# A change to a kernel

A Trainium2 kernel in raw Bass. Each change is traced through the code before it is run; then its result is given, and at the end why.

## The inputs

From the reference program:

~~~python
D_MODEL = 1024
BATCH = 1
SEQ = 512
DEPTH = 2
DEC_BATCH = 8
DEC_SEQ = 16
PAST_LEN = 1024
CHUNK = 64
N_MIXERS = 2
N_ATTN = (DEPTH + 1) // 2
N_GMLP = DEPTH // 2
N_HEADS = 8
HEAD_DIM = D_MODEL // N_HEADS
N_KV_HEADS = 2
ROPE_FRAC_DIV = 4
ROPE_THETA = 500000.0
N_IDX_HEADS = 8
IDX_DIM = 64
TOPK_MAX = 256
Q_BLOCK = 128
O_Q = N_HEADS * HEAD_DIM
O_K = O_Q + N_KV_HEADS * HEAD_DIM
O_V = O_K + N_KV_HEADS * HEAD_DIM
O_QI = O_V + N_IDX_HEADS * IDX_DIM
O_KI = O_QI + IDX_DIM
ATTN_PROJ = O_KI + N_IDX_HEADS
D_GM = D_MODEL
GM_GROUPS = 8
GM_CHUNK = 128
D_FF = 2816
CONV_W = 3
PLE_DIM = 256
EPS = 1e-6
NEG_INF = -1e30
kernel_name = 'hybrid_dsa_gmlp_streaming_step'
_drawn_inputs = setup_inputs
def setup_inputs(seed: int = 0) -> dict:
    key = jax.random.key(seed)
    ks = jax.random.split(key, 32)
    f32 = jnp.float32
    def nrm(k, shape, scale):
        return jax.random.normal(k, shape, f32) * scale
    def gain(k, shape):
        return 1.0 + 0.05 * jax.random.normal(k, shape, f32)
    return {
        'x_prompt': nrm(ks[0], (BATCH, SEQ, D_MODEL), 1.0),
        'x_sample': nrm(ks[1], (DEC_BATCH, DEC_SEQ, D_MODEL), 1.0),
        'cache_k': nrm(ks[2], (N_ATTN, DEC_BATCH, PAST_LEN, N_KV_HEADS, HEAD_DIM), 1.0),
        'cache_v': nrm(ks[3], (N_ATTN, DEC_BATCH, PAST_LEN, N_KV_HEADS, HEAD_DIM), 1.0),
        'cache_kidx': nrm(ks[4], (N_ATTN, DEC_BATCH, PAST_LEN, IDX_DIM), 1.0),
        'state_ffn_conv': nrm(ks[5], (DEPTH, DEC_BATCH, CONV_W - 1, 2 * D_FF), 1.0),
        'p_prompt': nrm(ks[6], (DEPTH, BATCH, SEQ, PLE_DIM), 1.0),
        'p_sample': nrm(ks[7], (DEPTH, DEC_BATCH, DEC_SEQ, PLE_DIM), 1.0),
        'norm_mix': gain(ks[8], (DEPTH, D_MODEL)),
        'attn_w_in': nrm(ks[9], (N_ATTN, D_MODEL, ATTN_PROJ), D_MODEL ** -0.5),
        'attn_q_norm': gain(ks[10], (N_ATTN, HEAD_DIM)),
        'attn_k_norm': gain(ks[11], (N_ATTN, HEAD_DIM)),
        'attn_w_out': nrm(ks[12], (N_ATTN, N_HEADS * HEAD_DIM, D_MODEL), (N_HEADS * HEAD_DIM) ** -0.5),
        'gmlp_w_in': nrm(ks[13], (N_GMLP, D_MODEL, 2 * D_GM), D_MODEL ** -0.5),
        'gmlp_v_norm': gain(ks[14], (N_GMLP, D_GM)),
        'gmlp_w_spatial': nrm(ks[15], (N_GMLP, GM_GROUPS, GM_CHUNK, GM_CHUNK), GM_CHUNK ** -0.5),
        'gmlp_b_spatial': gain(ks[16], (N_GMLP, GM_GROUPS, GM_CHUNK)),
        'gmlp_w_out': nrm(ks[17], (N_GMLP, D_GM, D_MODEL), D_GM ** -0.5),
        'norm_ffn': gain(ks[18], (DEPTH, D_MODEL)),
        'ffn_w_up': nrm(ks[19], (DEPTH, D_MODEL, 2 * D_FF), D_MODEL ** -0.5),
        'ffn_conv_w': nrm(ks[20], (DEPTH, CONV_W, 2 * D_FF), CONV_W ** -0.5),
        'ffn_conv_b': nrm(ks[21], (DEPTH, 2 * D_FF), 0.01),
        'ffn_w_down': nrm(ks[22], (DEPTH, D_FF, D_MODEL), D_FF ** -0.5),
        'norm_ple': gain(ks[23], (DEPTH, D_MODEL)),
        'ple_w_gate': nrm(ks[24], (DEPTH, D_MODEL, D_MODEL), D_MODEL ** -0.5),
        'ple_w_proj': nrm(ks[25], (DEPTH, PLE_DIM, D_MODEL), PLE_DIM ** -0.5),
    }
def setup_inputs(seed=0):
    import zlib
    import numpy as np
    out = dict(_drawn_inputs(seed))
    spreads = {}
    factors = {'attn_q_norm': 6.177, 'ffn_conv_b': 6.374, 'norm_ple': 5.291, 'gmlp_b_spatial': 2.678}
    for name, (base, spread) in spreads.items():
        noise = np.random.default_rng([zlib.crc32(name.encode()), seed]).standard_normal(out[name].shape)
        drawn = base * np.exp(spread * noise) if base else spread * noise
        out[name] = __import__('jax').numpy.asarray(drawn.astype(out[name].dtype))
    for name, factor in factors.items():
        out[name] = (out[name] * factor).astype(out[name].dtype)
    return out
~~~

## The kernel

This version passes the check below. Parts that the changes do not touch are left out, as marked.

~~~python
from contextlib import ExitStack
import concourse.bass as bass
from concourse import mybir
F32, F32R, BF16 = mybir.dt.float32, mybir.dt.float32r, mybir.dt.bfloat16
ACT = mybir.ActivationFunctionType
ALU = mybir.AluOpType
AX = mybir.AxisListType.X
P = 128
D = 1024
KC = D // P
TP, NB, TQ = 512, 8, 16
TS = NB * TQ
T = TP + TS
TT = T // P
PAST = 1024
KEYS = PAST + TQ
H, G, R = 8, 2, 4
HI = 8
# ... lines 19 to 28 stand in the diff
TAKEN = -3e38
TOPK_P, TOPK_S = 128, 256
KV = 3
WIDE_ROUNDS = 10
BITS = {4: 5, 5: 6, 6: 6, 7: 6, 8: 2}
LATE_BITS = 6
ZQ, ZK, ZV, ZQI, ZKI, ZW, ZEND = 0, 1024, 1280, 1536, 2048, 2112, 2120
PADW = 2 + TP + NB * (2 + TQ) + 16
# ... lines 37 to 56 stand in the diff
WKI = ZEND - ZKI
WIDTH = [D if k == PC else WKI if (name, i) == ("qkv", KI) else WU for name, i, k in UNITS]
OFFSET = [0]
# ... lines 60 to 63 left out
def bass_hybrid_step(nc, weights, xT_in, pT_in, gains_in, qkgain_in, rope_in, ident_in, onehot_in, qeq_in,
                     keyT_in, val_in, kidxT_in, pastT_in, convw_in, vgain_in, spat_in, spat_s_in, sbias_in,
                     yT_out, k_out, v_out, ki_out, gv_out, conv_out):
    with ExitStack() as ctx:
        def sb(name, shape, dt=F32, stack=ctx):
            return stack.enter_context(nc.sbuf_tensor(name, shape, dt))
        def sem(name):
            return ctx.enter_context(nc.semaphore(name))
        with ExitStack() as ix:
# ... lines 73 to 79 left out
            found = sb("found", [P, 8], F32, ix)
            guess = sb("guess", [P, 2], mybir.dt.int32, ix)
        xT = sb("xT", [P, KC, T])
# ... lines 83 to 92 stand in the diff
        ones = sb("ones", [P, P])
        eps = sb("eps", [P, 1])
# ... lines 95 to 100 left out
        at = ExitStack()
# ... lines 102 to 122 left out
        score_p = [None] + [sb(f"score_p{j}", [P, (j + 1) * P], F32, pj) for j in range(1, 4)]
        relu_p = [sb(f"relu_p{i}", [P, TP], F32, pj) for i in range(2)]
# ... lines 125 to 158 stand in the diff
            p_lo = sb("p_lo", [P, PC, T], F32R, pl)
            gate = sb("gate", [P, 2, T], F32, pl)
        with ExitStack() as gm:
# ... lines 162 to 174 stand in the diff
            return slots_lo[u >= BASE["attn_out"]][u % 2]
# ... lines 176 to 199 stand in the diff
        norm_keys = [(s, n) for s in NORMS for n in range(KC)]
# ... lines 201 to 280 left out
        cc = [(l, c) for l in range(2) for c in range(FC)]
        s_past = sem("s_past")
        pads, n_pads = sem("pads"), counts(cc)
        tail, n_tail = sem("tail"), counts(cc)
        s_tails = sem("s_tails")
        conv0, n_conv0 = sem("conv0"), counts(cj)
# ... lines 287 to 293 stand in the diff
        p_hi_ready, n_p_hi_ready = sem("p_hi_ready"), counts(range(2))
# ... lines 295 to 301 left out
        def halves(ap):
            return ap.rearrange("p (a t) -> p a t", a=2)
        def seqs(ap):
            return ap.rearrange("p (b q) -> p b q", b=NB)
        def f32(ap):
            return ap.bitcast(F32)
        def padded(ap, n):
            return ap[:, TP:TP + n * (TQ + 2)].rearrange("p (i e) -> p i e", e=TQ + 2)[:, :, 0:2]
        def chunks(width, size=512):
            return [(c, min(size, width - c)) for c in range(0, width, size)]
        def after_projection(eng):
            eng.wait_ge(free_act, n_free_act[LAST["qkv"], 1])
            eng.wait_ge(turned_out, len(n_turned_out))
            eng.wait_ge(s_kout, 32)
        def lower_part(eng, u):
# ... lines 317 to 323 stand in the diff
                if u >= 2:
                    lower_part(sp, u - 2)
                n = OFFSET[u + 1] - OFFSET[u]
                sp.dma_start(w_raw[u % 2][:, 0:n // P],
                             weights[OFFSET[u]:OFFSET[u + 1]].rearrange("(p c) -> p c", p=P)).then_inc(w_loaded[u % 2], 16)
            half = KC // 2 * WU
# ... lines 330 to 511 left out
                    scores(s + 1)
# ... lines 513 to 519 stand in the diff
                elif u >= 1:
                    pe.wait_ge(free_dve, n_free_dve[u - 1, j])
            def product_b(u, hi, lo, split, ready=None):
                K = UNITS[u][2]
                wh = w_hi(u)[:, 0:K * WU].rearrange("p (k c) -> p k c", k=K)
                wl = w_lo(u)[:, 0:K * WU].rearrange("p (k c) -> p k c", k=K)
                lower_part(pe, u)
                def part(j, ks):
                    for k in ks:
                        if ready and j == 0:
                            ready(k)
                        for n, (w, x) in enumerate(((wh, hi), (wh, lo), (wl, hi))):
                            for bank, t0, t1 in ((0, 0, split), (1, split, T)):
                                last = pe.matmul(psum[:, 2 * j + bank, 0:t1 - t0], w[:, k, P * j:P * j + P],
# ... lines 534 to 549 stand in the diff
                wl = w_lo(u)[:, 0:KC * w].rearrange("p (k c) -> p k c", k=KC)
                if u:
                    lower_part(pe, u)
                for j, tiles in enumerate((range(4), (4,))):
                    free(u, j)
                    if ready and j == 0:
                        for k in range(KC):
# ... lines 557 to 561 left out
                            for t in tiles:
                                out = psum[:, t // 2, WU * (t % 2):WU * (t % 2) + w]
                                for n, (x, ww) in enumerate(((hi, wh), (hi, wl), (lo, wh))):
                                    last = pe.matmul(out, x[:, k, P * t:P * t + P], ww[:, k, :],
                                                     start=(k == 0 and n == 0 and t % 2 == 0),
                                                     stop=(k == KC - 1 and n == 2 and t % 2 == 1),
                                                     skip_group_check=True)
# ... lines 569 to 684 left out
            def operand(stage):
                return lambda k: pe.wait_ge(op_lo, n_op_lo[stage, k])
# ... lines 687 to 696 left out
            for l in range(2):
                if l:
                    for i in range(4):
                        product_a(FIRST["gmlp_v"] + i, g_hi, g_lo, operand("mix1") if i == 0 else None)
                    for i in range(4):
# ... lines 702 to 714 stand in the diff
                    product_b(FIRST[f"ple{l}"] + 1 + i, a_hi, a_lo, T // 2, operand(f"ple{l}") if i == 0 else None)
        def index_act(act):
            for n, item in enumerate(idx_order):
                kind, a, c = item
# ... lines 719 to 829 left out
        def _(act):
            act.dma_start(gains[:, :, :], gains_in).then_inc(s_gain, 16)
            act.wait_ge(s_const_pool, 2)
            act.activation(warm[:, :], eps[:, :], ACT.Copy)
            def split_hi(u):
                if u >= NU:
# ... lines 836 to 844 stand in the diff
            def square_x(norm, n):
                k = norm_keys.index((norm, n))
                if k >= 2:
                    act.wait_ge(summed, n_summed[norm_keys[k - 2]])
# ... lines 849 to 855 stand in the diff
                act.activation(rcol[:, 1, :], rcol[:, 0, :], ACT.Sqrt).then_inc(col_rms, 1)
# ... lines 857 to 961 left out
            act.wait_ge(product, n_product[LAST["attn_out"], 1])
            for n in range(KC):
                operand_hi("ffn0", n, a_hi, xT[:, n, :], 1)
                if n == 1:
                    act.wait_ge(free_dve, n_free_dve[LAST["attn_out"], 1])
                    square_x("ffn0", KC - 1)
# ... lines 968 to 977 stand in the diff
                        act.wait_ge(pads, n_pads[l, c])
# ... lines 979 to 1007 stand in the diff
                                operand_hi(f"ple{l}", n, a_hi, xT[:, n, :], 2 if l == 0 else 5)
                def take_proj(n):
                    act.wait_ge(product, n_product[FIRST[f"ple{l}"], n])
                    act.activation(halves(proj[:, n, :]), bank2(n % 2, T // 2), ACT.Copy).then_inc(proj_ready, 1)
# ... lines 1012 to 1030 left out
        def padded16(ap):
            return ap[:, TP + 2 - 2:TP + NB * (TQ + 2)].rearrange("p (b e) -> p b e", e=TQ + 2)[:, :, 2:TQ + 2]
# ... lines 1033 to 1098 left out
        def _(dve):
            links = [0]
            def link(ins):
                links[0] += 1
                ins.then_inc(chain, 1)
                dve.wait_ge(chain, links[0])
            def split_lo(u):
# ... lines 1106 to 1114 stand in the diff
                                         in1=f32(hi[:, n, :]), op0=ALU.mult, op1=ALU.subtract).then_inc(op_lo, 1)
            def inverse_col(norm):
                dve.wait_ge(col_sum, n_col_sum[norm])
                dve.tensor_scalar(rcol[:, 0, :], psum[:, 5, 0:TT], 1.0 / D, EPS, ALU.mult, ALU.add).then_inc(col_ms, 1)
                dve.wait_ge(col_rms, n_col_rms[norm])
                link(dve.reciprocal(rcol[:, 2, :], rcol[:, 1, :]))
                link(dve.tensor_tensor(rcol[:, 3, :], rcol[:, 2, :], rcol[:, 2, :], ALU.mult))
                link(dve.tensor_tensor(rcol[:, 3, :], rcol[:, 3, :], rcol[:, 0, :], ALU.mult))
                link(dve.tensor_scalar(rcol[:, 3, :], rcol[:, 3, :], -0.5, 1.5, ALU.mult, ALU.add))
# ... lines 1124 to 1130 stand in the diff
                    dve.tensor_copy(square_sum[:, :], square[:, 0, :]).then_inc(summed, 1)
                else:
                    dve.wait_ge(summed, n_summed["mix0", n - 1])
                    dve.tensor_tensor(square_sum[:, :], square_sum[:, :], square[:, n % 2, :], ALU.add).then_inc(summed, 1)
            dve.wait_ge(s_gain, 16)
            for n in range(KC):
# ... lines 1137 to 1140 left out
                if n == 0:
                    dve.wait_ge(w0_hi, 1)
# ... lines 1143 to 1149 stand in the diff
            add_square(KC - 2)
            add_square(KC - 1)
            def rotate(zz, heads, width, half, tab, tables=None):
# ... lines 1153 to 1155 left out
                tmp = [zs[:, :, m * 64:m * 64 + n].rearrange("p t (h d) -> p t h d", d=half) for m in range(4)]
# ... lines 1157 to 1266 left out
            def add_product(u, j, n):
                dve.wait_ge(product, n_product[u, j])
                xn = halves(xT[:, n, :])
                dve.tensor_tensor(xn, bank2(j, T // 2), xn, ALU.add).then_inc(free_dve, 1)
# ... lines 1271 to 1276 left out
            for l in range(2):
                if l:
# ... lines 1279 to 1289 left out
                    for i in range(4):
                        u = FIRST["gmlp_u"] + i
                        split_lo(u + 1)
                        for j in range(2):
# ... lines 1294 to 1309 left out
                            dve.tensor_tensor(u_act[:, :], u_act[:, :], mixed[:, :], ALU.mult).then_inc(gated, 1)
                            operand_lo("gate", n, a_hi, a_lo, u_act[:, :])
                    for i in range(4):
                        split_lo(FIRST["gmlp_out"] + i + 1)
                        for j in range(2):
# ... lines 1315 to 1325 stand in the diff
                        if c >= 2:
                            dve.wait_ge(tail, n_tail[l, c - 2])
                        dve.wait_ge(pads, n_pads[l, c])
                        for j in range(2):
                            dve.wait_ge(product, n_product[u, j])
# ... lines 1331 to 1336 stand in the diff
                            link(dve.scalar_tensor_tensor(out=co[j][:, :], in0=ci[j][:, 1:1 + CW], scalar=convw[:, l, ch, 1:2],
# ... lines 1338 to 1362 stand in the diff
                split_lo(FIRST[f"ple{l}"] + 1)
                inverse_row(f"ple{l}")
                for i in range(4):
                    u = FIRST[f"ple{l}"] + 1 + i
                    split_lo(u + 1)
                    for j in range(2):
                        dve.wait_ge(product, n_product[u, j])
# ... lines 1370 to 1400 left out
        def _(pool):
# ... lines 1402 to 1404 left out
            def add_squares(norm):
                for n in range(KC):
# ... lines 1407 to 1410 left out
                    if n == 0:
# ... lines 1412 to 1417 left out
                        ins = pool.tensor_copy(square_sum[:, :], square[:, k % 2, :])
                    else:
                        ins = pool.tensor_tensor(square_sum[:, :], square_sum[:, :], square[:, k % 2, :], ALU.add)
# ... lines 1421 to 1428 left out
            pool.wait_ge(squared, n_squared["mix0", KC - 1])
# ... lines 1430 to 1436 stand in the diff
            pool.dma_start(ki_out[0:TP].rearrange("(t p) c -> p t c", p=P), z[KI % 2][:, 0:4, 0:DI]).then_inc(s_kiout, 16)
            pool.dma_start(ki_out[TP:T], z[KI % 2][:, 4, 0:DI]).then_inc(s_kiout, 16)
            pool.wait_ge(turned_out, n_turned_out[KI, 0])
            for b in range(NB):
                if b >= 2:
                    pool.wait_ge(idx_ready, n_idx_ready["s", b - 2, 2])
                pool.tensor_copy(kidx_b[b % 2][:, PAST:KEYS], kiT[:, TP + TQ * b:TP + TQ * b + TQ]).then_inc(kidx_new, 1)
# ... lines 1444 to 1488 left out
def kernel(**inputs):
# ... lines 1490 to 1528 left out
    for half, r in ((16, 32), (8, 16)):
# ... lines 1530 to 1540 left out
    spat = a["gmlp_w_spatial"][0].transpose(2, 0, 1)
# ... lines 1542 to 1571 left out
    for name, x in data.items():
# ... lines 1573 to 1576 left out
        args.append(nc.dram_tensor(f"in_{name}", x.shape, _mybir.dt.from_np(x.dtype), kind="ExternalInput").ap())
    for name, shape in outs.items():
        args.append(nc.dram_tensor(f"out_{name}", shape, F32, kind="ExternalOutput").ap())
# ... lines 1580 to 1588 left out
~~~

## The check

Each version is built for the chip and then run in the instruction-level simulator with its race detector on. The run must end, and the outputs must be finite and agree with the reference within bounds. A version can fail by a data race, a semaphore race, a deadlock, NaN or inf, wrong values, a read of memory that it has not written, or a refusal by the build. The simulator fills memory that was never written with NaN and refuses most reads of bytes that still belong to an earlier tile. The race detector takes semaphore waits and drains, with what follows from them, as order. Queue order serves between TensorE's matmuls and transposes, except in the row-tile case below; on another engine it does not order a compute instruction's write after an earlier compute instruction's read, whatever the distance. It also counts as data races, when nothing orders them, two engines on one PSUM bank and 32-partition quadrant, reads included; two matmuls from different row tiles of one tiling mode into one bank and quadrant; and two Pool instructions in which different Q7 cores both read or both write the same 16 partitions, the cores being counted from each operand's start partition. A wait on an engine's compute instruction covers its earlier compute instructions. Most reads of SBUF or PSUM bytes last written under another tensor's name are refused, padding included.

## Change 1, to the kernel above

~~~diff
--- before.py
+++ after.py
@@ -19,10 +19,10 @@
 DI = 64
 FF = 2816
 FC = FF // P
-PARTS = (8, 8, 6)
+PARTS = (4, 6, 6, 6)
 PC = 2
 WU = 256
-CONV_ROOM = 7424
+CONV_ROOM = 7280
 EPS = 1e-6
 SCALE = float(P) ** -0.5
 NEG = -1e30
@@ -37,20 +37,32 @@
 CW = TP + NB * (2 + TQ)
 def counts(keys):
     return {k: n + 1 for n, k in enumerate(keys)}
-def phases():
-    out = [("qkv", [KC] * 9), ("attn_out", [KC] * 4)]
+HT = T // 2
+def ffn_order():
+    last = len(PARTS) - 1
+    out = [("up", 0, i) for i in range(PARTS[0])]
+    for q in range(len(PARTS)):
+        if q < last:
+            out.append(("up", q + 1, 0))
+        out += [("down", q, i) for i in range(4)]
+        if q < last:
+            out += [("up", q + 1, i) for i in range(1, PARTS[q + 1])]
+    return out
+def units():
+    out = [("qkv", i, KC) for i in range(9)] + [("attn_out", i, KC) for i in range(4)]
     for l in range(2):
         if l:
-            out += [("gmlp_v", [KC] * 4), ("gmlp_u", [KC] * 4), ("gmlp_out", [KC] * 4)]
-        for q, n in enumerate(PARTS):
-            out += [(f"up{l}{q}", [KC] * n), (f"down{l}{q}", [n] * 4)]
-        out.append((f"ple{l}", [PC] + [KC] * 4))
+            out += [(name, i, KC) for name in ("gmlp_v", "gmlp_u", "gmlp_out") for i in range(4)]
+        out += [(f"{kind}{l}{q}", i, KC if kind == "up" else PARTS[q]) for kind, q, i in ffn_order()]
+        out += [(f"ple{l}", i, KC if i else PC) for i in range(5)]
     return out
-PH = phases()
-UNITS = [(name, i, k) for name, ks in PH for i, k in enumerate(ks)]
-BASE = {}
+UNITS = units()
+BASE, LAST_OF = {}, {}
 for _n, (_name, _i, _k) in enumerate(UNITS):
     BASE.setdefault(_name, _n)
+    LAST_OF[_name] = _n
+SEVEN = 7
+RING, HALF_RING = 10, 5
 KI, Q, KU, V = 2, 3, 7, 8
 ZSTART = [ZQI, ZQI + WU, ZKI, ZQ, ZQ + WU, ZQ + 2 * WU, ZQ + 3 * WU, ZK, ZV]
 INDEX_AFTER = 3
@@ -83,10 +95,8 @@
         w_raw = [sb(f"w_raw{i}", [P, KC * WU]) for i in range(2)]
         with ExitStack() as ix:
             relu_s = [sb(f"relu_s{i}", [P, KEYS], F32, ix) for i in range(2)]
-            found_eq = sb("found_eq", [P, KEYS], F32, ix)
         square = sb("square", [P, 2, T])
         square_sum = sb("square_sum", [P, T])
-        rms = sb("rms", [P, T])
         inv_rms = sb("inv_rms", [P, T])
         ident = sb("ident", [P, P])
         ident_b = sb("ident_b", [P, P], BF16)
@@ -125,34 +135,42 @@
         best = sb("best", [P, 4, 8], F32, pj)
         pj.close()
         ad = ExitStack()
-        key_b = [sb(f"key_b{i}", [P, G, KEYS], F32, ad) for i in range(KV)]
-        val_b = [sb(f"val_b{i}", [P, 9, G * P], F32, ad) for i in range(KV)]
         bias_p = [sb(f"bias_p{j}", [P, (j + 1) * P], BF16, ad) for j in range(4)]
         onehot = sb("onehot", [P, NB * P], BF16, ad)
         probs = [sb(f"probs{i}", [P, KEYS], F32, ad) for i in range(2)]
         probsT = [sb(f"probsT{i}", [P, 9, P], F32, ad) for i in range(2)]
         o_row = [sb(f"o_row{i}", [P, P], F32, ad) for i in range(2)]
         stat = sb("stat", [P, 4, 40], F32, ad)
+        key_b = [sb(f"key_b{i}", [P, G, KEYS], F32, ad) for i in range(KV)]
+        val_b = [sb(f"val_b{i}", [P, 9, G * P], F32, ad) for i in range(KV)]
         found_rank = sb("found_rank", [P, KEYS], F32, ad)
+        found_eq = sb("found_eq", [P, KEYS], F32, ad)
         ad.close()
         at.close()
         with ExitStack() as over:
             sb("before_proj", [P, 8, T], F32, over)
             proj = sb("proj", [P, KC, T], F32, over)
-        g_hi = sb("g_hi", [P, 8, T], F32R)
-        g_lo = sb("g_lo", [P, 8, T], F32R)
-        spat = [sb(f"spat{i}", [P, 2, P]) for i in range(2)]
-        sbias = [sb(f"sbias{i}", [P, P]) for i in range(2)]
-        sb("gap", [P, 600])
+        with ExitStack() as gs:
+            g_hi = sb("g_hi", [P, 8, T], F32R, gs)
+            g_lo = sb("g_lo", [P, 8, T], F32R, gs)
+            spat = [sb(f"spat{i}", [P, 2, P], F32, gs) for i in range(2)]
+            sbias = [sb(f"sbias{i}", [P, P], F32, gs) for i in range(2)]
+            vgain = sb("vgain", [P, D], F32, gs)
+        b_hi = sb("b_hi", [P, SEVEN, max(PARTS) // 2, HT], F32R)
+        with ExitStack() as tmp:
+            b_sum = sb("b_sum", [P, SEVEN, max(PARTS) // 2, HT], F32, tmp)
+        b_lo = sb("b_lo", [P, SEVEN, max(PARTS) // 2, HT], F32R)
         a_hi = sb("a_hi", [P, KC, T], F32R)
         a_lo = sb("a_lo", [P, KC, T], F32R)
         w_hi_1 = sb("w_hi_1", [P, KC * WU], F32R)
+        with ExitStack() as tmp:
+            w_sum_1 = sb("w_sum_1", [P, KC * WU], F32, tmp)
         w_lo_1 = sb("w_lo_1", [P, KC * WU], F32R)
         with ExitStack() as ff:
             conv_in = [[sb(f"conv_in{i}{j}", [P, PADW], F32, ff) for j in range(2)] for i in range(2)]
             conv = [[sb(f"conv{i}{j}", [P, CW], F32, ff) for j in range(2)] for i in range(2)]
             silu = sb("silu", [P, CW], F32, ff)
-            hidden = sb("hidden", [P, T], F32, ff)
+            hidden = [sb(f"hidden{i}", [P, T], F32, ff) for i in range(2)]
         with ExitStack() as pl:
             p_raw = sb("p_raw", [P, PC, T], F32, pl)
             p_hi = sb("p_hi", [P, PC, T], F32R, pl)
@@ -162,13 +180,15 @@
             v_tok = sb("v_tok", [P, TT, D], F32, gm)
             u_act = sb("u_act", [P, T], F32, gm)
             mixed = sb("mixed", [P, T], F32, gm)
-            vgain = sb("vgain", [P, D], F32, gm)
         with ExitStack() as top:
             sb("conv_room", [P, CONV_ROOM], F32, top)
             w_hi_2 = sb("w_hi_2", [P, KC * WU], F32R, top)
+            with ExitStack() as tmp:
+                w_sum_2 = sb("w_sum_2", [P, KC * WU], F32, tmp)
             w_lo_2 = sb("w_lo_2", [P, KC * WU], F32R, top)
         slots_hi = [w_hi_0, [w_hi_1, w_hi_2]]
         slots_lo = [w_lo_0, [w_lo_1, w_lo_2]]
+        slots_sum = [w_sum_1, w_sum_2]
         def w_hi(u):
             return slots_hi[u >= BASE["attn_out"]][u % 2]
         def w_lo(u):
@@ -176,24 +196,31 @@
         psum = ctx.enter_context(nc.psum_tensor("psum", [P, 8, 512], F32))
         flat = psum[:, :, :].rearrange("p b c -> p (b c)")
         NU = len(UNITS)
-        FIRST = {name: BASE[name] for name, _ in PH}
-        LAST = {name: BASE[name] + len(ks) - 1 for name, ks in PH}
+        FIRST, LAST = BASE, LAST_OF
         by_pool = [KI]
         by_proj = [u for u, (name, _, k) in enumerate(UNITS) if k == PC]
-        products_of = [KC if u in by_proj else 2 for u in range(NU)]
+        by_seven = [u for u, (name, _, _) in enumerate(UNITS) if name[:4] == "down"]
+        products_of = [KC if u in by_proj else SEVEN if u in by_seven else 2 for u in range(NU)]
         by_act = [u for u, (name, _, _) in enumerate(UNITS) if name in ("qkv", "gmlp_v")]
         by_dve = [u for u in range(NU) if u not in by_act and u not in by_proj]
         off_part = [sum(PARTS[:q]) for q in range(len(PARTS))]
-        up_unit = {(l, off_part[q] + i): FIRST[f"up{l}{q}"] + i
+        unit_of = {(name, i): u for u, (name, i, _) in enumerate(UNITS)}
+        up_unit = {(l, off_part[q] + i): unit_of[f"up{l}{q}", i]
                    for l in range(2) for q, n in enumerate(PARTS) for i in range(n)}
+        in_halves = [u for u in range(1, NU) if u - 1 in by_seven and u not in by_seven]
+        HI_ORDER, LO_ORDER = (0, 1, 3, 4, 2, 5, 6), (0, 1, 2, 3, 4, 5, 6)
+        def pieces(order):
+            return [(u, s) for u in range(NU)
+                    for s in (order if u in by_seven else (0, 1) if u in in_halves else (0,))]
         w_loaded = [sem("w_loaded0"), sem("w_loaded1")]
-        w_hi_ready, n_w_hi_ready = sem("w_hi_ready"), counts(range(NU))
+        w_hi_ready, n_w_hi_ready = sem("w_hi_ready"), counts(pieces(HI_ORDER))
         s_w0, w0_hi, w0_lo = sem("s_w0"), sem("w0_hi"), sem("w0_lo")
-        w_lo_ready, n_w_lo_ready = sem("w_lo_ready"), counts([u for u in range(NU) if u not in by_pool])
+        w_lo_ready, n_w_lo_ready = sem("w_lo_ready"), counts([k for k in pieces(LO_ORDER) if k[0] not in by_pool])
+        w_sum, n_w_sum = sem("w_sum"), counts([(u, s) for u in by_seven for s in (3, 4, 2, 6)])
         w_lo_pool, n_w_lo_pool = sem("w_lo_pool"), counts(by_pool)
         product, n_product = sem("product"), counts([(u, j) for u in range(NU) for j in range(products_of[u])])
         free_act, n_free_act = sem("free_act"), counts([(u, j) for u in by_act for j in range(2)])
-        free_dve, n_free_dve = sem("free_dve"), counts([(u, j) for u in by_dve for j in range(2)])
+        free_dve, n_free_dve = sem("free_dve"), counts([(u, j) for u in by_dve for j in range(products_of[u])])
         op_keys = [(s, n) for s in OPERANDS for n in range(KC)]
         op_hi, n_op_hi = sem("op_hi"), counts(op_keys)
         op_lo, n_op_lo = sem("op_lo"), counts(op_keys)
@@ -287,7 +314,8 @@
         conv_done, n_conv_done = sem("conv_done"), counts(cj)
         silu_done, n_silu_done = sem("silu_done"), counts(cc)
         h_ready, n_h_ready = sem("h_ready"), counts(cc)
-        h_hi, n_h_hi = sem("h_hi"), counts(cc)
+        h_hi, n_h_hi = sem("h_hi"), counts([(l, c, s) for l, c in cc for s in range(1 + c % 2)])
+        h_sum, n_h_sum = sem("h_sum"), counts(cc)
         h_lo, n_h_lo = sem("h_lo"), counts(cc)
         nn = [(l, n) for l in range(2) for n in range(KC)]
         s_p = sem("s_p")
@@ -317,7 +345,33 @@
             if u in by_pool:
                 eng.wait_ge(w_lo_pool, n_w_lo_pool[u])
             else:
-                eng.wait_ge(w_lo_ready, n_w_lo_ready[u])
+                eng.wait_ge(w_lo_ready, n_w_lo_ready[u, 6 if u in by_seven else 1 if u in in_halves else 0])
+        def group_of(u):
+            n = UNITS[u][1]
+            return u - n, n, UNITS[u][2] // 2 * P
+        def ring_block(u, s):
+            u0, n, size = group_of(u)
+            at = (SEVEN * n + s) % RING
+            pair = u0 % 2 if at < HALF_RING else 1 - u0 % 2
+            c = at % HALF_RING * size
+            return slots_hi[1][pair][:, c:c + size], slots_lo[1][pair][:, c:c + size], slots_sum[pair][:, c:c + size]
+        def block_free(eng, u, s):
+            u0, n, _ = group_of(u)
+            g = SEVEN * n + s
+            if g >= RING:
+                eng.wait_ge(product, n_product[u0 + (g - RING) // SEVEN, (g - RING) % SEVEN])
+            else:
+                before = u0 - 2 if g < HALF_RING else u0 - 1
+                eng.wait_ge(product, n_product[before, products_of[before] - 1])
+        def quarter(u, m, h):
+            K = UNITS[u][2]
+            return w_raw[u % 2][:, 0:K * WU].rearrange("p (k e m c) -> p e m k c", e=2, m=2, c=P)[:, h, m]
+        def chunked_block(ap):
+            return ap.rearrange("p (k c) -> p k c", c=P)
+        def half_wait(eng, u, part):
+            u0, n, size = group_of(u - 1)
+            s = min(-(-1024 * (part + 1) // size), HALF_RING) - 2
+            eng.wait_ge(product, n_product[u - 1, s])
         @block.sync
         def _(sp):
             def load_unit(u):
@@ -513,7 +567,9 @@
         @block.tensor
         def _(pe):
             def free(u, j):
-                if u - 1 in by_proj:
+                if u - 1 in by_seven:
+                    pe.wait_ge(free_dve, n_free_dve[u - 1, 5 + j])
+                elif u - 1 in by_proj:
                     pe.wait_ge(proj_ready, n_proj_ready[int(UNITS[u - 1][0][3]), KC - 2 + j])
                 elif u - 1 in by_act:
                     pe.wait_ge(free_act, n_free_act[u - 1, j])
@@ -534,16 +590,35 @@
                                                  x[:, k, t0:t1], start=(k == 0 and n == 0),
                                                  stop=(k == K - 1 and n == 2))
                     return last
-                ahead = ready and UNITS[u][0][:4] == "down"
-                if ahead:
-                    for j in range(2):
-                        free(u, j)
-                        part(j, range(K - 1))
                 for j in range(2):
-                    if not ahead:
-                        free(u, j)
-                    part(j, range(K - 1, K) if ahead else range(K)).then_inc(product, 1)
+                    free(u, j)
+                    part(j, range(K)).then_inc(product, 1)
                     extra(u, j)
+            def product_seven(u, l, q):
+                u0, n, _ = group_of(u)
+                half = UNITS[u][2] // 2
+                sum_bank, one_bank, two_bank = (6, 4, 5) if n % 2 == 0 else (2, 0, 1)
+                c0 = off_part[q]
+                for s in range(SEVEN):
+                    pe.wait_ge(w_lo_ready, n_w_lo_ready[u, s])
+                    if s == 0 and n == 1:
+                        free(u0, 1)
+                    if s == 0 and n >= 2:
+                        pe.wait_ge(free_dve, n_free_dve[u - 2, 6])
+                    if s in (2, 4, 6):
+                        pe.wait_ge(free_dve, n_free_dve[u, s - 2])
+                    if s == 5:
+                        pe.wait_ge(free_dve, n_free_dve[u, 3])
+                    bank = {1: one_bank, 3: two_bank, 5: two_bank}.get(s, sum_bank)
+                    wh, wl = (chunked_block(w) for w in ring_block(u, s)[0:2])
+                    for m in range(half):
+                        if n == 0:
+                            pe.wait_ge(h_lo, n_h_lo[l, c0 + 2 * m + (s > 0)])
+                        for i, (w, x) in enumerate(((wh, b_hi), (wh, b_lo), (wl, b_hi))):
+                            last = pe.matmul(psum[:, bank, 0:HT], w[:, m, :], x[:, s, m, :],
+                                             start=(s in (0, 1, 3) and m == 0 and i == 0),
+                                             stop=(m == half - 1 and i == 2), skip_group_check=True)
+                    last.then_inc(product, 1)
             def product_a(u, hi, lo, ready=None):
                 w = WIDTH[u]
                 wh = w_hi(u)[:, 0:KC * w].rearrange("p (k c) -> p k c", k=KC)
@@ -702,13 +777,12 @@
                         product_b(FIRST["gmlp_u"] + i, g_hi, g_lo, T // 2)
                     for i in range(4):
                         product_b(FIRST["gmlp_out"] + i, a_hi, a_lo, T // 2, operand("gate") if i == 0 else None)
-                for q, n in enumerate(PARTS):
-                    for i in range(n):
-                        product_b(FIRST[f"up{l}{q}"] + i, a_hi, a_lo, 256,
-                                  operand(f"ffn{l}") if q == i == 0 else None)
-                    for i in range(4):
-                        product_b(FIRST[f"down{l}{q}"] + i, g_hi, g_lo, T // 2,
-                                  (lambda k: pe.wait_ge(h_lo, n_h_lo[l, off_part[q] + k])) if i == 0 else None)
+                for kind, q, i in ffn_order():
+                    u = unit_of[f"{kind}{l}{q}", i]
+                    if kind == "up":
+                        product_b(u, a_hi, a_lo, 256, operand(f"ffn{l}") if q == i == 0 else None)
+                    else:
+                        product_seven(u, l, q)
                 product_proj(FIRST[f"ple{l}"], l)
                 row_stats(f"ple{l}")
                 for i in range(4):
@@ -836,9 +910,26 @@
                     return
                 n = (OFFSET[u + 1] - OFFSET[u]) // P
                 act.wait_ge(w_loaded[u % 2], 16 * (u // 2 + 1))
+                if u in in_halves:
+                    for part in range(2):
+                        half_wait(act, u, part)
+                        cols = slice(part * n // 2, (part + 1) * n // 2)
+                        act.activation(w_hi(u)[:, cols], w_raw[u % 2][:, cols], ACT.Copy).then_inc(w_hi_ready, 1)
+                    return
                 if u >= 2:
                     act.wait_ge(product, n_product[u - 2, products_of[u - 2] - 1])
                 act.activation(w_hi(u)[:, 0:n], w_raw[u % 2][:, 0:n], ACT.Copy).then_inc(w_hi_ready, 1)
+            def split_seven_hi(u, order):
+                act.wait_ge(w_loaded[u % 2], 16 * (u // 2 + 1))
+                for s in order:
+                    block_free(act, u, s)
+                    hi, _, total = ring_block(u, s)
+                    if s in (0, 1, 5):
+                        src = quarter(u, int(s == 5), int(s != 0))
+                    else:
+                        act.wait_ge(w_sum, n_w_sum[u, s])
+                        src = chunked_block(total)
+                    act.activation(chunked_block(hi), src, ACT.Copy).then_inc(w_hi_ready, 1)
             def operand_hi(stage, n, dst, src, gain=None):
                 act.activation(dst[:, n, :], src, ACT.Copy, scale=1.0 if gain is None else gains[:, gain, n:n + 1])\
                    .then_inc(op_hi, 1)
@@ -849,7 +940,7 @@
                 act.activation(square[:, k % 2, :], xT[:, n, :], ACT.Square).then_inc(squared, 1)
             def root_row(norm):
                 act.wait_ge(row_sum, n_row_sum[norm])
-                act.activation(rms[:, :].rearrange("p (a t) -> p a t", a=2), psum[:, 6:8, 0:T // 2], ACT.Sqrt,
+                act.activation(inv_rms[:, :].rearrange("p (a t) -> p a t", a=2), psum[:, 6:8, 0:T // 2], ACT.Sqrt,
                                bias=eps[:, 0:1], scale=1.0 / D).then_inc(row_rms, 1)
             def root_col(norm):
                 act.wait_ge(col_ms, n_col_ms[norm])
@@ -968,10 +1059,25 @@
             for l in range(2):
                 if l:
                     gated_mlp_act(act, split_hi, root_col, root_row, operand_hi, square_x)
-                for q, np_ in enumerate(PARTS):
-                    for i in range(np_):
+                def hide_even(c, m):
+                    act.wait_ge(h_ready, n_h_ready[l, c])
+                    act.activation(b_hi[:, 0, m, :], hidden[0][:, 0:HT], ACT.Copy).then_inc(h_hi, 1)
+                def hide_odd(c, m):
+                    act.wait_ge(h_ready, n_h_ready[l, c])
+                    act.activation(b_hi[:, 1:7:5, m, :], halves(hidden[1][:, :]), ACT.Copy).then_inc(h_hi, 1)
+                    act.wait_ge(h_sum, n_h_sum[l, c])
+                    act.activation(b_hi[:, 2:6, m, :], b_sum[:, 2:6, m, :], ACT.Copy).then_inc(h_hi, 1)
+                for kind, q, i in ffn_order():
+                    u = unit_of[f"{kind}{l}{q}", i]
+                    if kind == "up":
                         c = off_part[q] + i
-                        split_hi(FIRST[f"up{l}{q}"] + i + 1)
+                        if q and i == 1:
+                            act.wait_ge(product, n_product[LAST[f"down{l}{q - 1}"], 6])
+                            hide_even(c - 1, 0)
+                        if u + 1 in by_seven:
+                            split_seven_hi(u + 1, (0, 1, 3, 4, 2))
+                        else:
+                            split_hi(u + 1)
                         if q == i == 0:
                             root_row(f"ffn{l}")
                         ci, co = conv_in[c % 2], conv[c % 2]
@@ -979,29 +1085,34 @@
                         if c >= 2:
                             act.wait_ge(h_ready, n_h_ready[l, c - 2])
                         for j in range(2):
-                            act.wait_ge(free_dve, n_free_dve[FIRST[f"up{l}{q}"] + i, j])
+                            act.wait_ge(free_dve, n_free_dve[u, j])
                             ch = j * FC + c
                             act.activation(co[j][:, :], ci[j][:, 2:2 + CW], ACT.Identity,
                                            bias=convw[:, l, ch, 3:4], scale=convw[:, l, ch, 2:3])\
                                .then_inc(conv0, 1)
+                        if u + 1 in by_seven:
+                            split_seven_hi(u + 1, (5, 6))
                         act.wait_ge(conv_done, n_conv_done[l, c, 0])
                         if c >= 1:
                             act.wait_ge(h_ready, n_h_ready[l, c - 1])
                         act.activation(silu[:, :], co[0][:, :], ACT.Silu).then_inc(silu_done, 1)
-                        act.wait_ge(h_ready, n_h_ready[l, c])
-                        if i == 0 and q:
-                            act.wait_ge(product, n_product[LAST[f"down{l}{q - 1}"], 1])
                         if i == 0 and not q and l:
                             act.wait_ge(product, n_product[LAST["gmlp_u"], 1])
-                        act.activation(g_hi[:, i, :], hidden[:, :], ACT.Copy).then_inc(h_hi, 1)
-                    for i in range(4):
-                        split_hi(FIRST[f"down{l}{q}"] + i + 1)
+                        if i % 2:
+                            hide_odd(c, i // 2)
+                        elif not (q and i == 0):
+                            hide_even(c, i // 2)
+                    else:
+                        if u + 1 in by_seven:
+                            split_seven_hi(u + 1, HI_ORDER)
+                        else:
+                            split_hi(u + 1)
                         if q == len(PARTS) - 1:
                             if i == 2:
                                 act.wait_ge(s_p, 16 * (l + 1))
                                 act.activation(p_hi[:, :, :], p_raw[:, :, :], ACT.Copy).then_inc(p_hi_ready, 1)
+                            act.wait_ge(free_dve, n_free_dve[u, 6])
                             for n in (2 * i, 2 * i + 1):
-                                act.wait_ge(free_dve, n_free_dve[FIRST[f"down{l}{q}"] + i, n % 2])
                                 square_x(f"ple{l}", n)
                                 if n == 0:
                                     act.wait_ge(product, n_product[LAST[f"up{l}{q}"], 1])
@@ -1106,9 +1217,39 @@
                 if u >= NU:
                     return
                 n = (OFFSET[u + 1] - OFFSET[u]) // P
-                dve.wait_ge(w_hi_ready, n_w_hi_ready[u])
+                dve.wait_ge(w_hi_ready, n_w_hi_ready[u, 0])
                 dve.tensor_tensor(w_lo(u)[:, 0:n], w_raw[u % 2][:, 0:n], f32(w_hi(u)[:, 0:n]), ALU.subtract)\
                    .then_inc(w_lo_ready, 1)
+            def split_lo_half(u, part):
+                n = (OFFSET[u + 1] - OFFSET[u]) // P
+                cols = slice(part * n // 2, (part + 1) * n // 2)
+                dve.wait_ge(w_hi_ready, n_w_hi_ready[u, part])
+                dve.tensor_tensor(w_lo(u)[:, cols], w_raw[u % 2][:, cols], f32(w_hi(u)[:, cols]), ALU.subtract)\
+                   .then_inc(w_lo_ready, 1)
+            def weight_sum(u, s):
+                dve.wait_ge(w_loaded[u % 2], 16 * (u // 2 + 1))
+                block_free(dve, u, s)
+                out = chunked_block(ring_block(u, s)[2])
+                if s == 3:
+                    ins = dve.tensor_tensor(out, quarter(u, 0, 0), quarter(u, 1, 0), ALU.subtract)
+                elif s == 4:
+                    ins = dve.tensor_tensor(out, quarter(u, 1, 0), quarter(u, 1, 1), ALU.add)
+                elif s == 2:
+                    dve.wait_ge(w_sum, n_w_sum[u, 4])
+                    ins = dve.tensor_tensor(out, chunked_block(ring_block(u, 4)[2]), quarter(u, 0, 0), ALU.subtract)
+                else:
+                    dve.wait_ge(w_sum, n_w_sum[u, 2])
+                    ins = dve.tensor_tensor(out, quarter(u, 0, 1), chunked_block(ring_block(u, 2)[2]), ALU.subtract)
+                ins.then_inc(w_sum, 1)
+            def split_seven_lo(u, s):
+                hi, lo, total = (chunked_block(w) for w in ring_block(u, s))
+                dve.wait_ge(w_hi_ready, n_w_hi_ready[u, s])
+                if s in (0, 1, 5):
+                    src = quarter(u, int(s == 5), int(s != 0))
+                else:
+                    dve.wait_ge(w_sum, n_w_sum[u, 6])
+                    src = total
+                dve.tensor_tensor(lo, src, f32(hi), ALU.subtract).then_inc(w_lo_ready, 1)
             def operand_lo(stage, n, hi, lo, src, gain=None):
                 dve.wait_ge(op_hi, n_op_hi[stage, n])
                 dve.scalar_tensor_tensor(out=lo[:, n, :], in0=src, scalar=1.0 if gain is None else gains[:, gain, n:n + 1],
@@ -1124,7 +1265,7 @@
                 dve.tensor_tensor(rcol[:, 4, :], rcol[:, 2, :], rcol[:, 3, :], ALU.mult).then_inc(col_inv, 1)
             def inverse_row(norm):
                 dve.wait_ge(row_rms, n_row_rms[norm])
-                link(dve.reciprocal(inv_rms[:, :], rms[:, :]))
+                link(dve.reciprocal(inv_rms[:, :], inv_rms[:, :]))
             def add_square(n):
                 dve.wait_ge(squared, n_squared["mix0", n])
                 if n == 0:
@@ -1143,7 +1284,7 @@
                     dve.tensor_tensor(w_lo(0)[:, 0:WU * KC // 2], w_raw[0][:, 0:WU * KC // 2],
                                       f32(w_hi(0)[:, 0:WU * KC // 2]), ALU.subtract).then_inc(w0_lo, 1)
                 if n == 1:
-                    dve.wait_ge(w_hi_ready, n_w_hi_ready[0])
+                    dve.wait_ge(w_hi_ready, n_w_hi_ready[0, 0])
                     dve.tensor_tensor(w_lo(0)[:, WU * KC // 2:], w_raw[0][:, WU * KC // 2:],
                                       f32(w_hi(0)[:, WU * KC // 2:]), ALU.subtract).then_inc(w_lo_ready, 1)
             split_lo(1)
@@ -1315,11 +1456,48 @@
                             add_product(FIRST["gmlp_out"] + i, j, 2 * i + j)
                     for n in range(KC):
                         operand_lo("ffn1", n, a_hi, a_lo, xT[:, n, :], 4)
-                for q, np_ in enumerate(PARTS):
-                    for i in range(np_):
+                def hide_even(c, m):
+                    dve.wait_ge(h_ready, n_h_ready[l, c])
+                    dve.tensor_tensor(b_sum[:, 4, m, :], hidden[0][:, HT:T], hidden[0][:, 0:HT], ALU.subtract)\
+                       .then_inc(h_sum, 1)
+                    dve.wait_ge(h_hi, n_h_hi[l, c, 0])
+                    dve.tensor_tensor(b_lo[:, 0, m, :], hidden[0][:, 0:HT], f32(b_hi[:, 0, m, :]), ALU.subtract)\
+                       .then_inc(h_lo, 1)
+                def hide_odd(c, m):
+                    dve.wait_ge(h_sum, n_h_sum[l, c - 1])
+                    dve.wait_ge(h_ready, n_h_ready[l, c])
+                    link(dve.tensor_tensor(b_sum[:, 2, m, :], hidden[1][:, HT:T], b_sum[:, 4, m, :], ALU.subtract))
+                    dve.tensor_tensor(b_sum[:, 3, m, :], hidden[1][:, HT:T], hidden[0][:, HT:T], ALU.subtract)
+                    dve.tensor_tensor(b_sum[:, 5, m, :], hidden[1][:, 0:HT], b_sum[:, 2, m, :], ALU.subtract)\
+                       .then_inc(h_sum, 1)
+                    dve.wait_ge(h_hi, n_h_hi[l, c, 0])
+                    dve.tensor_tensor(b_lo[:, 1:7:5, m, :], halves(hidden[1][:, :]), f32(b_hi[:, 1:7:5, m, :]), ALU.subtract)
+                    dve.wait_ge(h_hi, n_h_hi[l, c, 1])
+                    dve.tensor_tensor(b_lo[:, 2:6, m, :], b_sum[:, 2:6, m, :], f32(b_hi[:, 2:6, m, :]), ALU.subtract)\
+                       .then_inc(h_lo, 1)
+                def add_seven(u, s, i):
+                    sum_bank, one_bank, two_bank = (6, 4, 5) if i % 2 == 0 else (2, 0, 1)
+                    bank, n, h = ((sum_bank, 0, 0), (one_bank, 0, 0), (sum_bank, 1, 0), (two_bank, 1, 1), (sum_bank, 1, 1),
+                                  (two_bank, 1, 0), (sum_bank, 0, 1))[s]
+                    dve.wait_ge(product, n_product[u, s])
+                    if s:
+                        dve.wait_ge(free_dve, n_free_dve[u, s - 1])
+                    x = xT[:, 2 * i + n, HT * h:HT * h + HT]
+                    dve.tensor_tensor(x, psum[:, bank, 0:HT], x, ALU.add).then_inc(free_dve, 1)
+                for kind, q, i in ffn_order():
+                    u = unit_of[f"{kind}{l}{q}", i]
+                    nxt = u + 1
+                    if kind == "up":
                         c = off_part[q] + i
-                        u = FIRST[f"up{l}{q}"] + i
-                        split_lo(u + 1)
+                        if q and i == 1:
+                            hide_even(c - 1, 0)
+                        if nxt in by_seven:
+                            for s in (3, 4, 2):
+                                weight_sum(nxt, s)
+                            for s in (0, 1):
+                                split_seven_lo(nxt, s)
+                        else:
+                            split_lo(nxt)
                         if q == i == 0:
                             inverse_row(f"ffn{l}")
                         ci, co = conv_in[c % 2], conv[c % 2]
@@ -1331,6 +1509,10 @@
                             dve.tensor_tensor(halves(ci[j][:, 2:2 + TP]), bank2(j, 256), halves(inv_rms[:, 0:TP]), ALU.mult)
                             dve.tensor_tensor(padded18(ci[j]), seqs(psum[:, 2 * j + 1, 256:384]), seqs(inv_rms[:, TP:T]),
                                               ALU.mult).then_inc(free_dve, 1)
+                        if nxt in by_seven:
+                            weight_sum(nxt, 6)
+                            for s in (2, 3, 4):
+                                split_seven_lo(nxt, s)
                         for j in range(2):
                             dve.wait_ge(conv0, n_conv0[l, c, j])
                             ch = j * FC + c
@@ -1338,25 +1520,55 @@
                                                           in1=co[j][:, :], op0=ALU.mult, op1=ALU.add))
                             dve.scalar_tensor_tensor(out=co[j][:, :], in0=ci[j][:, 0:CW], scalar=convw[:, l, ch, 0:1],
                                                      in1=co[j][:, :], op0=ALU.mult, op1=ALU.add).then_inc(conv_done, 1)
+                            if nxt in by_seven:
+                                split_seven_lo(nxt, 5 + j)
                         dve.wait_ge(silu_done, n_silu_done[l, c])
                         dve.wait_ge(conv_done, n_conv_done[l, c, 1])
                         if c:
                             dve.wait_ge(h_lo, n_h_lo[l, c - 1])
-                        dve.tensor_tensor(hidden[:, 0:TP], silu[:, 0:TP], co[1][:, 0:TP], ALU.mult)
-                        dve.tensor_tensor(seqs(hidden[:, TP:T]), padded16(silu), padded16(co[1]), ALU.mult)\
+                        hid = hidden[c % 2]
+                        dve.tensor_tensor(hid[:, 0:TP], silu[:, 0:TP], co[1][:, 0:TP], ALU.mult)
+                        dve.tensor_tensor(seqs(hid[:, TP:T]), padded16(silu), padded16(co[1]), ALU.mult)\
                            .then_inc(h_ready, 1)
-                        dve.wait_ge(h_hi, n_h_hi[l, c])
-                        dve.tensor_tensor(g_lo[:, i, :], hidden[:, :], f32(g_hi[:, i, :]), ALU.subtract).then_inc(h_lo, 1)
-                    for i in range(4):
-                        u = FIRST[f"down{l}{q}"] + i
-                        split_lo(u + 1)
+                        if i % 2:
+                            hide_odd(c, i // 2)
+                        elif not (q and i == 0):
+                            hide_even(c, i // 2)
+                    else:
                         final = q == len(PARTS) - 1
+                        seven = nxt in by_seven
+                        if seven:
+                            split_seven_lo(nxt, 0)
+                            split_seven_lo(nxt, 1)
+                        add_seven(u, 0, i)
+                        if seven:
+                            weight_sum(nxt, 3)
+                        add_seven(u, 1, i)
+                        if seven:
+                            weight_sum(nxt, 4)
+                            weight_sum(nxt, 2)
+                        add_seven(u, 2, i)
+                        add_seven(u, 3, i)
+                        if seven:
+                            weight_sum(nxt, 6)
+                            for s in (2, 3):
+                                split_seven_lo(nxt, s)
+                        else:
+                            split_lo_half(nxt, 0)
+                        add_seven(u, 4, i)
+                        if seven:
+                            for s in (4, 5):
+                                split_seven_lo(nxt, s)
+                        else:
+                            split_lo_half(nxt, 1)
+                        add_seven(u, 5, i)
+                        if seven:
+                            split_seven_lo(nxt, 6)
+                        add_seven(u, 6, i)
                         if final and i == 2:
                             dve.wait_ge(p_hi_ready, n_p_hi_ready[l])
                             dve.tensor_tensor(p_lo[:, :, :], p_raw[:, :, :], f32(p_hi[:, :, :]), ALU.subtract)\
                                .then_inc(p_lo_ready, 1)
-                        for j in range(2):
-                            add_product(u, j, 2 * i + j)
                         if final:
                             for n in (2 * i, 2 * i + 1):
                                 operand_lo(f"ple{l}", n, a_hi, a_lo, xT[:, n, :], 2 if l == 0 else 5)
@@ -1430,7 +1642,7 @@
             pool.memset(w_sel[:, :], 0.0).then_inc(pool_zero, 1)
             for u in by_pool:
                 n = (OFFSET[u + 1] - OFFSET[u]) // P
-                pool.wait_ge(w_hi_ready, n_w_hi_ready[u])
+                pool.wait_ge(w_hi_ready, n_w_hi_ready[u, 0])
                 pool.tensor_tensor(w_lo(u)[:, 0:n], w_raw[u % 2][:, 0:n], f32(w_hi(u)[:, 0:n]), ALU.subtract)\
                     .then_inc(w_lo_pool, 1)
             pool.wait_ge(z_done, n_z_done[KI])
~~~

### Trace

1. Hunks in order.
- PARTS becomes (4, 6, 6, 6), CONV_ROOM 7280; `ffn_order`, `units`, SEVEN, RING, HALF_RING.
- `found_eq` moves from `ix` to `ad`; `rms` goes; `key_b`/`val_b` move later in `ad`.
- `g_hi`, `g_lo`, `spat`, `sbias`, `vgain` go into scope `gs`, overlaid by `b_hi`, `b_lo`; `b_sum` lies on `b_lo`, `w_sum_*` on `w_lo_*`; `hidden` doubles.
- Semaphores: `w_hi_ready`, `w_lo_ready` per piece; new `w_sum`, `h_sum`; 7 products per down unit.
- Ring helpers; PE `free`, `product_seven`; ACT `split_seven_hi`, `hide_*`, in-place `root_row`; DVE `weight_sum`, `split_seven_lo`, `add_seven`.
- Pool: key `[u, 0]`.

2. Order of units. `ffn_order` gives up(0,0..3), up(1,0), down(0,0..3), up(1,1..5), up(2,0), down(1,..), and finally up(3,1..5), down(3,..). Parts sum to 22 = FC. `off_part` is 0, 4, 10, 16, all even, so `hidden[c % 2]` matches `i % 2`. The weight packing is in left-out lines; the tuples of UNITS keep their form.

3. Algebra. `quarter(u, m, h)` is output half m, inner parity h. Weights by s: A11, A12, S2=S1-A11, S3=A11-A21, S1=A21+A22, A22, S4=A12-S2. Operands: B11, B21, T2=B22-T1, T3=B22-B12, T1=B12-B11, B21-T2, B22. The sum bank holds M1, then M1+M6 at s=2, +M5 at s=4, +M3 at s=6. The second bank holds M7, then M7 plus A22(B21-T2). `add_seven` gives C11 from s=0,1; C21 from s=2,5; C22 from s=3,4; C12 from s=6. That is Winograd's form with the right signs. Starts at s in (0,1,3) only; s=2,4,5,6 add onto set bits, and the banks are distinct, so no other start clears them meanwhile.

4. PSUM. Even n uses 6,4,5, odd n uses 2,0,1; the preceding up uses 0 to 3. n=1 waits `free(u0, 1)`, the up's second evacuation. n>=2 waits `free_dve[u - 2, 6]`. s=2,4,6 wait the read s-2, and s=5 waits read 3. Does n=0 enter bank 6 unguarded? ACT's root_row read bank 6; DVE's `inverse_row` waited `row_rms` in up 0, and PE waits a later DVE `w_lo_ready`. For q>=1 the last read of n=2 is an earlier DVE instruction than the awaited split. After n=3, j=0 (banks 0,1) waits add 5, which reads bank 1; j=1 waits add 6, which reads bank 2. Closed.

5. Ring capacity. K=6 gives 384 columns, five per slot 1920 <= 2048; K=4 gives 1280. g = 7n+s reuses g-10. n=0: g=0..4 lie in the pair of u0-2 and wait it, g=5,6 wait u0-1. n=1, s=3: g=10 waits product (u0,0), and s=2: g=9 waits u0-1. n=2, s=6: g=20 waits g=10. n=3: g=21..27 sit at 1..7. Closed by `block_free`, called by ACT for every hi and by DVE for every sum.

6. Do DVE and ACT deadlock over the ring? In down n=0, `weight_sum(nxt, 3)` waits (u0,0) after add 0, `weight_sum(4)` waits (u0,1) after add 1, `weight_sum(6)` g=13 waits (u0,3) after add 3. `split_seven_lo(nxt, 0)` at n=1 needs g=4, (u0,4), already consumed. For n=3: s=3 g=24 waits g=14, (u0+2,0), after its add. In the up before a group, the three sums need only u0-2, and sum 6 follows the up's evacuation. ACT's order (0,1,3,4,2) then (5,6) equals HI_ORDER, and DVE's lo order 0..6 equals LO_ORDER. No cycle.

7. Sum over lo. Block 4's sum is read by s=2, block 2's by s=6; `split_seven_lo` of a sum waits `w_sum[u, 6]` and the hi. The in-place subtract then renames the same bytes to `w_lo`. Only then does PE read. Closed.

8. Half units. After n=3, K=6: part 0 waits s=min(3,5)-2=1, block at 2, covering 1152 columns; part 1 waits s=3, block at 4. K=4: s=2, block at 3, exactly 1024 columns; then s=3. The block at 0 was g=20, earlier. `lower_part` uses piece 1. The next unit waits the last product of u-2, n=3. The projection unit has 2048 columns too. Closed.

9. Hidden operands. c=4 is computed before down(0) but `b_hi[0]` is written only at i==1, where ACT waits `n_product[LAST[...], 6]`; DVE has already waited it in `add_seven(u, 6, i)`. h_hi runs c even once, odd twice, in ACT order. Does `hidden[1]` at c=5 deadlock on `h_lo[4]`? `hide_even(c - 1, 0)` precedes it in that unit. Hidden[0] at c=6 waits h_lo[5], after every read of c=4. b_sum 3 and 5 are ordered before the in-place lo by ACT's `h_sum` wait and `h_hi[.., 1]`. Three m slots suffice for six chunks.

10. In-place `inv_rms`. ACT's next sqrt waits `row_sum` of the new norm, whose squares follow `free_dve[u, 6]`, after DVE's last up evacuation. The reciprocal waits `row_rms` and is linked. Other readers are in left-out lines.

11. xT. Add s waits add s-1, so s=4 and s=5 follow s=3 and s=2 on the same bytes. `square_x` waits add 6 and `operand_lo` waits `op_hi`, issued by ACT after that. Closed.

12. Sizes. ff: 10784 + 10496 + 2624 + 5120 = 29024 <= 7280*4 = 29120. gm 25600 and pl 20480 fit. gs is 48128, b_hi plus b_lo 53760, so a_hi clears both. ix now needs 8320 against square, square_sum, inv_rms = 10240, so `found_eq` had to leave. Net top growth is 7328 - 2560 - 576 = 4192 bytes; the total needs left-out allocations, as does the overlap of `at` with a_hi.

13. Overlay in time. In layer 1, b_hi and b_sum land on g_hi, g_lo, spat, sbias, vgain; ACT waits the last gmlp_u product, and DVE has waited an up product behind all gated PE work. In layer 0, spat at 40960, sbias at 43008 and vgain at 44032 fall on b_lo, s=3 to 5. Their loads must follow down(3,3); those DMA lines are left out and unchanged, so this stays open. The old vgain already overlaid `hidden`, so its load already waited at least until late in layer 0.

14. Operands. `b_hi[:, 1:7:5, m, :]` is [P,2,320] against `halves`; DVE adds take one PSUM input; f32r outputs are rounded by their writing engine. 320 columns fit a bank. Legal.

15. Weighing. Every printed dependency closes. The riskiest new access is the ring block written while PE still reads block g-10, closed by `block_free`'s product wait. What remains is the unseen timing of the spat, sbias and vgain loads over layer 0's b_lo, a possible data race, and the unseen space total. The forecast is a pass.

Verdict before the run: it passes the check (chance of passing: 66 in 100).

### Result

The version passed the check. It also gave the right result on a Trainium2 chip.

## Why change 1 passed

A near version failed with a data race:

~~~text
RaceCondition: Single-core race (core 0)
WRITE(hidden1) without proper synchronization with prior op READ(w_hi_2) which is PE instruction #2301, but this WRITE is only synchronized with PE instructions through #2297.
Prior Instruction I-3122 :  PE Matmult out=[dt.float32@psum_set+512:[[4096, 128], [1, 384]]] in=[dt.float32r@a_lo_set+256:[[5120, 128], [1, 384]], dt.float32r@w_hi_2_set:[[2048, 128], [1, 128]]] start_tensor_calc=False stop_tensor_calc=False tile_size=(128, 128) tile_position=(0, 0) 
[cut]
~~~

From that version to this one:

~~~diff
--- before.py
+++ after.py
@@ -23,5 +23,5 @@
 PC = 2
 WU = 256
-CONV_ROOM = 7248
+CONV_ROOM = 7280
 EPS = 1e-6
 SCALE = float(P) ** -0.5
~~~

The tight place is the overlay. The `ff` buffers lie over `conv_room`, and `w_hi_2` starts where `CONV_ROOM` ends. Per partition, in fp32 columns: four `conv_in` of 674 make 2696, four `conv` of 656 make 2624, `silu` is 656, and the two `hidden` of 640 make 1280. The sum is 7256. `CONV_ROOM = 7280` holds it with 24 columns over. How the allocator rounds each tensor is not printed; rounding to 32 bytes would bring the sum to exactly 7280.

With 7248 the buffers overrun by at least 8 columns. `hidden1`, allocated last, then ends inside `w_hi_2`. The message names that pair: a WRITE of `hidden1` against a PE read of `w_hi_2` from its first column, 128 wide, with `a_lo` moving into 384 columns. That fits an up unit's product (likely). DVE's multiply into `hidden` waits `silu_done`, `conv_done` and `h_lo`, none of which covers that later matmul.

The rule is the checker's, from the message: a write needs a wait covering another engine's earlier read of the same bytes. The kernel before the change had one `hidden`, and `ff` took 6616 columns. Its 7424 was the `gm` sum with `vgain` in it. Moving `vgain` out and doubling `hidden` made `ff` the larger user.

The trace in hindsight. The forecast was right. Step 12 decided it: "29024 <= 7280*4 = 29120" is the bound the near version broke, since 7248*4 is 28992, 32 bytes short. The step summed unrounded sizes, and the allocator's rounding is not printed. Step 15 named the ring as the riskiest access instead; that guard was sound, but the near run does not test it. Step 13 left the `spat`, `sbias` and `vgain` loads open on left-out lines, and step 12 left open the space total and `at` against `a_hi`. The build and the race detector's clean run settle these for the simulator; the chip run gave the right result. Step 10 also rested on unseen readers of `inv_rms`.

To carry over. When buffers are added to or moved between scopes that overlay one region sized by a hand-written constant, re-add every scope in that constant's units, with allocator rounding, and compare the largest with it.
